# Start-up loads, first-projection pacing and deferred row scaling in layer A

A Trainium2 kernel in Tile, reviewed for correctness before it was run.

## The reference

~~~python
import math
import jax, jax.numpy as jnp
from jax import lax
import numpy as np
D_MODEL = 2048
BATCH = 1
SEQ = 256
DEPTH = 2
N_A_LAYERS = DEPTH // 2
N_B_LAYERS = DEPTH - N_A_LAYERS
MLA_HEADS = 16
Q_LORA = 512
KV_LORA = 512
QK_NOPE = 128
QK_ROPE = 64
V_HEAD = 128
ROPE_THETA = 10000.0
ATTN_Q_BLOCK = 128
MOBA_HEADS = 16
MOBA_HEAD = D_MODEL // MOBA_HEADS
MOBA_BLOCK = 256
MOBA_TOPK = 3
MOBA_Q_CHUNK = 32
REL_BUCKETS = 32
REL_MAX_DIST = 128
D_FF = 5632
CONV_WIDTH = 3
EPS = 1e-6
NEG = -1e30
kernel_name = 'hybrid_mla_moba_yoco'
def rms_norm(x, g):
    xf = x.astype(jnp.float32)
    y = xf * lax.rsqrt(jnp.mean(xf * xf, axis=-1, keepdims=True) + EPS)
    return (y * g.astype(jnp.float32)).astype(x.dtype)
def rope(x, pos):
    half = x.shape[-1] // 2
    inv = ROPE_THETA ** (-jnp.arange(half, dtype=jnp.float32) / half)
    ang = (pos.astype(jnp.float32)[..., None] * inv)[:, :, None, :]
    cos, sin = jnp.cos(ang), jnp.sin(ang)
    x1 = x[..., :half].astype(jnp.float32)
    x2 = x[..., half:].astype(jnp.float32)
    return jnp.concatenate([x1 * cos - x2 * sin, x1 * sin + x2 * cos], axis=-1).astype(x.dtype)
def rel_bucket(dist):
    n = jnp.maximum(dist, 0)
    max_exact = REL_BUCKETS // 2
    nf = jnp.maximum(n, 1).astype(jnp.float32)
    large = max_exact + (jnp.log(nf / max_exact) / math.log(REL_MAX_DIST / max_exact)
                         * (REL_BUCKETS - max_exact)).astype(jnp.int32)
    large = jnp.minimum(large, REL_BUCKETS - 1)
    return jnp.where(n < max_exact, n, large)
def causal_dense_attention(q, k, v, scale):
    B, S, H, Dq = q.shape
    nq = S // ATTN_Q_BLOCK
    qb = q.reshape(B, nq, ATTN_Q_BLOCK, H, Dq).transpose(1, 0, 2, 3, 4)
    k_idx = jnp.arange(S)
    def one_block(args):
        i, qblk = args
        logits = jnp.einsum('bqhd,bkhd->bhqk', qblk, k).astype(jnp.float32) * scale
        q_idx = i * ATTN_Q_BLOCK + jnp.arange(ATTN_Q_BLOCK)
        mask = k_idx[None, :] <= q_idx[:, None]
        logits = jnp.where(mask[None, None], logits, NEG)
        p = jax.nn.softmax(logits, axis=-1).astype(v.dtype)
        return jnp.einsum('bhqk,bkhd->bqhd', p, v)
    out = lax.map(one_block, (jnp.arange(nq), qb))
    return out.transpose(1, 0, 2, 3, 4).reshape(B, S, H, v.shape[-1])
def mla_mixer(xn, pos, w_in, q_norm_g, w_q_up, kv_norm_g, w_kv_up, w_o):
    B, S, _ = xn.shape
    h = xn @ w_in
    c_q, c_kv, k_r = jnp.split(h, [Q_LORA, Q_LORA + KV_LORA], axis=-1)
    q = (rms_norm(c_q, q_norm_g) @ w_q_up).reshape(B, S, MLA_HEADS, QK_NOPE + QK_ROPE)
    q = jnp.concatenate([q[..., :QK_NOPE], rope(q[..., QK_NOPE:], pos)], axis=-1)
    kv = (rms_norm(c_kv, kv_norm_g) @ w_kv_up).reshape(B, S, MLA_HEADS, QK_NOPE + V_HEAD)
    k_nope, v = kv[..., :QK_NOPE], kv[..., QK_NOPE:]
    k_r = rope(k_r[:, :, None, :], pos)
    k = jnp.concatenate([k_nope, jnp.broadcast_to(k_r, (B, S, MLA_HEADS, QK_ROPE))], axis=-1)
    o = causal_dense_attention(q, k, v, (QK_NOPE + QK_ROPE) ** -0.5)
    return o.reshape(B, S, MLA_HEADS * V_HEAD) @ w_o
def shared_moba_kv(h, pos, kv_norm_g, w_kv):
    B, S, _ = h.shape
    kv = rms_norm(h, kv_norm_g) @ w_kv
    k, v = jnp.split(kv, 2, axis=-1)
    nb = -(-S // MOBA_BLOCK)
    pad = nb * MOBA_BLOCK - S
    k = jnp.pad(k, ((0, 0), (0, pad), (0, 0))).reshape(B, nb, MOBA_BLOCK, MOBA_HEADS, MOBA_HEAD)
    v = jnp.pad(v, ((0, 0), (0, pad), (0, 0))).reshape(B, nb, MOBA_BLOCK, MOBA_HEADS, MOBA_HEAD)
    k_mean = jnp.mean(k.astype(jnp.float32), axis=2).astype(k.dtype)
    pos_kb = jnp.pad(pos, ((0, 0), (0, pad))).reshape(B, nb, MOBA_BLOCK)
    return k, v, k_mean, pos_kb
def moba_attention_seq(q, kb, vb, kmean, pos_q, pos_kb, bias_hb):
    S, H, Dk = q.shape
    NB = kb.shape[0]
    topk = min(MOBA_TOPK, NB)
    scale = Dk ** -0.5
    nchunk = S // MOBA_Q_CHUNK
    qc = q.reshape(nchunk, MOBA_Q_CHUNK, H, Dk)
    pc = pos_q.reshape(nchunk, MOBA_Q_CHUNK)
    kbT = kb.transpose(2, 0, 1, 3)
    vbT = vb.transpose(2, 0, 1, 3)
    head_ix = jnp.arange(H)
    blk_ix = jnp.arange(NB)
    def one_chunk(args):
        c, qq, pq = args
        t = c * MOBA_Q_CHUNK + jnp.arange(MOBA_Q_CHUNK)
        own = (c * MOBA_Q_CHUNK) // MOBA_BLOCK
        gate = jnp.einsum('qhd,nhd->qhn', qq, kmean).astype(jnp.float32)
        gate = jnp.where((blk_ix < own)[None, None, :], gate, -jnp.inf)
        _, sel = lax.top_k(gate, topk)
        valid = sel < own
        k_sel = kbT[head_ix[None, :, None], sel]
        v_sel = vbT[head_ix[None, :, None], sel]
        p_sel = pos_kb[sel]
        s_sel = jnp.einsum('qhd,qhnld->qhnl', qq, k_sel).astype(jnp.float32) * scale
        s_sel = s_sel + bias_hb[head_ix[None, :, None, None], rel_bucket(pq[:, None, None, None] - p_sel)]
        s_sel = jnp.where(valid[..., None], s_sel, NEG)
        k_own = lax.dynamic_index_in_dim(kb, own, 0, keepdims=False)
        v_own = lax.dynamic_index_in_dim(vb, own, 0, keepdims=False)
        p_own = lax.dynamic_index_in_dim(pos_kb, own, 0, keepdims=False)
        s_own = jnp.einsum('qhd,lhd->qhl', qq, k_own).astype(jnp.float32) * scale
        s_own = s_own + bias_hb[head_ix[None, :, None], rel_bucket(pq[:, None, None] - p_own[None, None, :])]
        causal = (own * MOBA_BLOCK + jnp.arange(MOBA_BLOCK))[None, :] <= t[:, None]
        s_own = jnp.where(causal[:, None, :], s_own, NEG)
        logits = jnp.concatenate([s_sel.reshape(MOBA_Q_CHUNK, H, topk * MOBA_BLOCK), s_own], axis=-1)
        p = jax.nn.softmax(logits, axis=-1).astype(vb.dtype)
        p_s = p[..., :topk * MOBA_BLOCK].reshape(MOBA_Q_CHUNK, H, topk, MOBA_BLOCK)
        p_o = p[..., topk * MOBA_BLOCK:]
        return (jnp.einsum('qhnl,qhnld->qhd', p_s, v_sel)
                + jnp.einsum('qhl,lhd->qhd', p_o, v_own))
    out = lax.map(one_chunk, (jnp.arange(nchunk), qc, pc))
    return out.reshape(S, H, vb.shape[-1])
def moba_mixer(xn, pos, w_q, w_o, rel_bias, kb, vb, kmean, pos_kb):
    B, S, _ = xn.shape
    q = (xn @ w_q).reshape(B, S, MOBA_HEADS, MOBA_HEAD)
    o = jax.vmap(moba_attention_seq, in_axes=(0, 0, 0, 0, 0, 0, None))(
        q, kb, vb, kmean, pos, pos_kb, rel_bias.T)
    return o.reshape(B, S, MOBA_HEADS * MOBA_HEAD) @ w_o
def conv_glu_ffn(xn, w_in, conv_w, conv_b, w_out):
    S = xn.shape[1]
    h = xn @ w_in
    hp = jnp.pad(h, ((0, 0), (CONV_WIDTH - 1, 0), (0, 0)))
    h = sum(hp[:, j:j + S] * conv_w[j] for j in range(CONV_WIDTH)) + conv_b
    gate, up = jnp.split(h, 2, axis=-1)
    return (jax.nn.gelu(gate, approximate=True) * up) @ w_out
def setup_inputs(seed: int = 0) -> dict:
    key = jax.random.key(seed)
    ks = jax.random.split(key, 20)
    f32 = jnp.float32
    def w(k, shape, fan_in):
        return jax.random.normal(k, shape, f32) * (fan_in ** -0.5)
    def gain(k, shape):
        return 1.0 + 0.02 * jax.random.normal(k, shape, f32)
    x = jax.random.normal(ks[0], (BATCH, SEQ, D_MODEL), f32)
    offs = jax.random.randint(ks[1], (BATCH, 1), 0, 1024, dtype=jnp.int32)
    positions = jnp.arange(SEQ, dtype=jnp.int32)[None, :] + offs
    return {
        'x': x,
        'positions': positions,
        'norm_gains': gain(ks[2], (DEPTH, 4, D_MODEL)),
        'a_w_in': w(ks[3], (N_A_LAYERS, D_MODEL, Q_LORA + KV_LORA + QK_ROPE), D_MODEL),
        'a_q_norm': gain(ks[4], (N_A_LAYERS, Q_LORA)),
        'a_w_q_up': w(ks[5], (N_A_LAYERS, Q_LORA, MLA_HEADS * (QK_NOPE + QK_ROPE)), Q_LORA),
        'a_kv_norm': gain(ks[6], (N_A_LAYERS, KV_LORA)),
        'a_w_kv_up': w(ks[7], (N_A_LAYERS, KV_LORA, MLA_HEADS * (QK_NOPE + V_HEAD)), KV_LORA),
        'a_w_o': w(ks[8], (N_A_LAYERS, MLA_HEADS * V_HEAD, D_MODEL), MLA_HEADS * V_HEAD),
        'b_kv_norm': gain(ks[9], (D_MODEL,)),
        'b_w_kv': w(ks[10], (D_MODEL, 2 * MOBA_HEADS * MOBA_HEAD), D_MODEL),
        'b_w_q': w(ks[11], (N_B_LAYERS, D_MODEL, MOBA_HEADS * MOBA_HEAD), D_MODEL),
        'b_w_o': w(ks[12], (N_B_LAYERS, MOBA_HEADS * MOBA_HEAD, D_MODEL), MOBA_HEADS * MOBA_HEAD),
        'rel_bias': 0.1 * jax.random.normal(ks[13], (REL_BUCKETS, MOBA_HEADS), f32),
        'ffn_w_in': w(ks[14], (DEPTH, D_MODEL, 2 * D_FF), D_MODEL),
        'ffn_conv_w': w(ks[15], (DEPTH, CONV_WIDTH, 2 * D_FF), CONV_WIDTH),
        'ffn_conv_b': 0.02 * jax.random.normal(ks[16], (DEPTH, 2 * D_FF), f32),
        'ffn_w_out': w(ks[17], (DEPTH, D_FF, D_MODEL), D_FF),
    }
def reference(x, positions, norm_gains, a_w_in, a_q_norm, a_w_q_up, a_kv_norm, a_w_kv_up, a_w_o,
              b_kv_norm, b_w_kv, b_w_q, b_w_o, rel_bias, ffn_w_in, ffn_conv_w, ffn_conv_b, ffn_w_out):
    h = x
    shared = None
    for layer in range(DEPTH):
        g = norm_gains[layer]
        if layer == N_A_LAYERS:
            shared = shared_moba_kv(h, positions, b_kv_norm, b_w_kv)
        xn = rms_norm(h, g[0])
        if layer < N_A_LAYERS:
            mix = mla_mixer(xn, positions, a_w_in[layer], a_q_norm[layer], a_w_q_up[layer],
                            a_kv_norm[layer], a_w_kv_up[layer], a_w_o[layer])
        else:
            j = layer - N_A_LAYERS
            kb, vb, kmean, pos_kb = shared
            mix = moba_mixer(xn, positions, b_w_q[j], b_w_o[j], rel_bias, kb, vb, kmean, pos_kb)
        h = h + rms_norm(mix, g[1])
        f = conv_glu_ffn(rms_norm(h, g[2]), ffn_w_in[layer], ffn_conv_w[layer],
                         ffn_conv_b[layer], ffn_w_out[layer])
        h = h + rms_norm(f, g[3])
    return h
_drawn_inputs = setup_inputs
def setup_inputs(seed=0):
    import zlib
    import numpy as np
    out = dict(_drawn_inputs(seed))
    spreads = {}
    factors = {'a_q_norm': 3.634, 'b_kv_norm': 4.584}
    for name, (base, spread) in spreads.items():
        noise = np.random.default_rng([zlib.crc32(name.encode()), seed]).standard_normal(out[name].shape)
        drawn = base * np.exp(spread * noise) if base else spread * noise
        out[name] = __import__('jax').numpy.asarray(drawn.astype(out[name].dtype))
    for name, factor in factors.items():
        out[name] = (out[name] * factor).astype(out[name].dtype)
    return out
~~~

## The kernel before

This version passed the check below.

Parts that the change does not touch are left out, as marked.

~~~python
import math
from contextlib import ExitStack
import numpy as np
import concourse.bass as bass
import concourse.tile as tile
from concourse import mybir
from concourse._compat import with_exitstack
from concourse.masks import make_identity
F32 = mybir.dt.float32
F32R = mybir.dt.float32r
BF16 = mybir.dt.bfloat16
I32 = mybir.dt.int32
AF = mybir.ActivationFunctionType
OP = mybir.AluOpType
AX = mybir.AxisListType
P = 128
S = 256
D = 2048
KB = D // P
H = 16
NOPE, ROPE, VH, HD = 128, 64, 128, 128
LORA = 512
LKB = LORA // P
FF = 5632
NF = FF // P
EPS = 1e-6
NEG = -1e30
BUCKETS, MAXD = 32, 128
NK = 384
WT = 1024
WARM0, WARM1 = 10, 6
ORDER = np.arange(P).reshape(P // 2, 2).T.reshape(P)
def _consts():
    half = ROPE // 2
    inv = (np.float32(10000.0) ** (-np.arange(half, dtype=np.float32) / np.float32(half))).astype(np.float32)
    ex = BUCKETS // 2
    thr = [-3e38] + [float(b) for b in range(1, ex)]
    thr += [float(math.ceil(ex * (MAXD / ex) ** ((b - ex) / (BUCKETS - ex)) - 1e-9)) for b in range(ex, BUCKETS)]
    q = np.arange(P)[:, None]
    k = np.arange(P)[None, :]
    diag = np.where(k <= q, 0.0, NEG).astype(np.float32)[ORDER][:, ORDER]
    mask = np.concatenate([diag, np.zeros((P, P), np.float32), diag], axis=1)
    c = np.zeros((P, NK + half + 1), np.float32)
    c[:, :NK] = mask
    c[:, NK:NK + half] = inv[None, :]
    c[:, NK + half] = np.tile(np.array(thr, np.float32), P // BUCKETS)
    return c
@with_exitstack
def hybrid(ctx: ExitStack, tc: tile.TileContext, a: dict, out: bass.AP):
    nc = tc.nc
    cst = ctx.enter_context(tc.tile_pool(name="cst", bufs=1))
    big = ctx.enter_context(tc.tile_pool(name="big", bufs=30))
    wp = ctx.enter_context(tc.tile_pool(name="wp", bufs=3))
    tmp = ctx.enter_context(tc.tile_pool(name="tmp", bufs=2))
    psum = ctx.enter_context(tc.tile_pool(name="psum", bufs=8, space=bass.MemoryType.PSUM))
# ... lines 56 to 60 left out
    def bank():
        return psum.tile([P, 512], F32, tag="ps", name=nm("ps"))
    def slot(dt, s):
        return big.tile([P, WT], dt, tag="big", name=nm(s))
# ... lines 65 to 70 left out
    def rows(v):
        return v.rearrange("p (t b a) -> p t b a", a=2, b=P // 2)
    def t1(shape, dt, tag, bufs=2):
        return tmp.tile(shape, dt, tag=tag, bufs=bufs, name=nm(tag))
    def k2():
        return t1([P, 512], F32, "k2", 8)
    def split_hi(hi, src, g=None):
        nc.scalar.activation(hi, src, AF.Copy, scale=1.0 if g is None else g)
    def split_lo(lo, src, hi, g=None):
        if g is None:
            nc.vector.tensor_tensor(lo, src, hi.bitcast(F32), op=OP.subtract)
        else:
            nc.vector.scalar_tensor_tensor(lo, src, g, hi.bitcast(F32), op0=OP.mult, op1=OP.subtract)
    def split(hi, lo, src, g=None):
        split_hi(hi, src, g)
        split_lo(lo, src, hi, g)
    def parts(n, s):
        hi = [by_k(slot(F32R, s + "h")) for _ in range(n // 4)]
        lo = [by_k(slot(F32R, s + "l")) for _ in range(n // 4)]
        return (lambda kb: hi[kb // 4][:, kb % 4]), (lambda kb: lo[kb // 4][:, kb % 4])
    def pairs(n, s):
        xs = [slot(F32R, s).rearrange("p (k v t) -> p k v t", k=2, v=2) for _ in range(n // 2)]
        return (lambda kb: xs[kb // 2][:, kb % 2, 0]), (lambda kb: xs[kb // 2][:, kb % 2, 1]), xs
    gcol = cst.tile([P, 5 * KB + 2 * LKB], F32, name="gcol")
    nc.sync.dma_start(gcol, a["gcol"])
    def gain(i, kb):
        return gcol[:, i + kb:i + kb + 1]
    G_A, G_F0, G_KV, G_B, G_F1, G_CQ, G_CKV = [KB * i for i in range(6)] + [5 * KB + LKB]
    plan = []
    def want(name, idx, kn, goff=None, n=WT, cn=WT):
        for kb in range(kn):
            src = a[name]
            for i in idx:
                src = src[i]
            gs = [(0, n, None)]
            if goff is not None:
                m = WT // cn
                gs = [(j * cn, (j + 1) * cn, gain(goff, kb * m + j)) for j in range(m)]
            plan.append(((name, *idx, kb), src[kb], n, gs))
    def want_out(name, kn):
        want(name + "_a", (), kn)
        for c in range(2):
            want(name + "_b", (c,), kn // 2)
    def want_ffn(l):
        want("w_ffn_in0", (l,), KB)
        for i in range(NF // 2 - 2):
            want("w_ffn_in1", (l, i), KB // 2)
        want_out(f"w_ffn_out{l}", NF)
    want("w_a_in_kv", (), KB, n=576)
    want("w_a_in_q", (), KB // 2)
    for c in range(2):
        want("w_k_nope", (c,), LKB)
# ... lines 123 to 127 left out
    want_ffn(0)
    want("w_bk0", (), KB, G_KV)
    for n, m, goff in (("w_bk1", 2, G_KV), ("w_bq", 4, G_B)):
        for c in range(m):
            want(n, (c,), KB // 2, goff, cn=512)
    for c in range(2):
        want("w_bv", (c,), KB, G_KV)
    want_out("b_w_o", H)
    want_ffn(1)
    raws, tiles, used = [], [], [0]
    def load_to(i):
        while len(raws) <= min(i, len(plan) - 1):
            _, src, n, _ = plan[len(raws)]
            raw = wp.tile([P, WT], F32, tag="raw", bufs=4, name=nm("raw"))
            nc.sync.dma_start(raw[:, :n], src)
            raws.append(raw)
    jobs = {}
# ... lines 145 to 149 left out
    def prepare_to(end):
        ahead = range(len(tiles), min(end, len(plan)))
        for i in ahead:
            load_to(i)
            hi = wp.tile([P, WT], F32R, tag="whi", bufs=3, name=nm("whi"))
            lo = wp.tile([P, WT], F32R, tag="wlo", bufs=3, name=nm("wlo"))
            for c0, c1, g in plan[i][3]:
                split_hi(hi[:, c0:c1], raws[i][:, c0:c1], g)
            tiles.append((hi, lo))
        run("s0")
        for i in ahead:
            for c0, c1, g in plan[i][3]:
                split_lo(tiles[i][1][:, c0:c1], raws[i][:, c0:c1], tiles[i][0][:, c0:c1], g)
    def weights(*key, end=None):
        k = used[0]
        assert plan[k][0] == key, (plan[k][0], key)
        run("v0")
        prepare_to(k + 1 + min(k, 2) if end is None else end)
        run("v1")
        run("s1")
        load_to(k + 6)
        used[0] += 1
        return tiles[k]
    x0 = parts(KB, "x")
    xraw = [slot(F32, "xraw") for _ in range(4)]
    h = cst.tile([P, 2, D], F32, name="h")
    def load_x(c, j0, j1):
        nc.sync.dma_start(xraw[c][:, j0 * S:j1 * S], a["xT"][c][:, j0 * S:j1 * S])
    def x_raw(kb):
        return xraw[kb // 4][:, (kb % 4) * S:(kb % 4 + 1) * S]
    def split_x_hi(kb):
        split_hi(x0[0](kb), x_raw(kb), gain(G_A, kb))
    def split_x_lo(kb):
        split_lo(x0[1](kb), x_raw(kb), x0[0](kb), gain(G_A, kb))
    def split_x(kb):
        split_x_hi(kb)
        split_x_lo(kb)
    load_x(0, 0, 1)
    load_to(0)
    load_x(0, 1, 2)
    load_to(1)
    load_x(0, 2, 4)
    load_x(1, 0, 4)
    load_to(3)
    epst = cst.tile([P, 1], F32, name="epst")
    nc.vector.memset(epst, EPS)
    zero = cst.tile([P, 512], BF16, name="zero")
    nc.vector.memset(zero, 0.0)
    ident = cst.tile([P, P], F32, name="ident")
    make_identity(nc, ident)
    ones = cst.tile([P, P], F32, name="ones")
    nc.gpsimd.memset(ones, 1.0)
    con = cst.tile([P, NK + ROPE // 2 + 1], F32, name="con")
    mask = con[:, :NK]
    posc_i = cst.tile([P, 2], I32, name="posc_i")
    rel = cst.tile([P, 2, H], F32, name="rel")
    nc.gpsimd.memset(rel, 0.0)
    def load_small():
        nc.sync.dma_start(con, a["consts"])
        nc.sync.dma_start(posc_i, a["positions"].rearrange("o (t p) -> p (o t)", p=P))
        for kg in range(4):
            nc.gpsimd.dma_start(rel[kg * 32:(kg + 1) * 32, 0], a["rel_bias"])
            nc.gpsimd.dma_start(rel[kg * 32 + 1:(kg + 1) * 32, 1], a["rel_bias"][:BUCKETS - 1])
    def keep_warm(n):
        ps = bank()
        for _ in range(n):
            nc.tensor.matmul(ps, zero[:, :P], zero, start=True, stop=True)
    def sqrt_ready():
        junk = t1([P, 1], F32, "tot", 4)
        nc.scalar.activation(junk, epst, AF.Sqrt)
    sqrt_ready()
    keep_warm(WARM0)
    split_x(0)
    def rstd_of(ssq, width, n):
        tot = t1([P, 2], F32, "tot", 4)
        nc.vector.tensor_reduce(tot, ssq, axis=AX.X, op=OP.add)
        sd = t1([P, 2], F32, "sd", 4)
        nc.scalar.activation(sd, tot, AF.Sqrt, bias=epst, scale=1.0 / width)
        r = t1([P, 2], F32, n, 2)
        nc.vector.reciprocal(r, sd)
        return r
    def square_sum(src, acc):
        junk = k2()
        nc.scalar.activation(junk[:, :src.shape[-1]], src, AF.Square, accum_out=acc)
    def transpose_pair(src, ps):
        for j in range(2):
            for t in range(2):
                nc.tensor.transpose(ps[:, j * S + t * P:j * S + (t + 1) * P], src[:, t, j * P:(j + 1) * P], ident)
    def split_pair(ps, kb, pr, goff):
        def pieces():
            if goff is None:
                xs = pr[2][kb // 2]
                yield xs[:, :, 0], xs[:, :, 1], by_k(ps), None
            else:
                for j in range(2):
                    yield pr[0](kb + j), pr[1](kb + j), ps[:, j * S:(j + 1) * S], gain(goff, kb + j)
        return (lambda: [split_hi(hi, src, g) for hi, _, src, g in pieces()]), (lambda: [split_lo(lo, src, hi, g) for hi, lo, src, g in pieces()])
    def diag_rows(r):
        dg = k2()[:, :S]
        for t in range(2):
            nc.vector.tensor_scalar(dg[:, t * P:(t + 1) * P], ident, r[:, t:t + 1], None, op0=OP.mult)
        return dg
    def bcast_rows(dg):
        ps = bank()
        nc.tensor.matmul(ps[:, :S], ones, woven(dg), start=True, stop=True)
        rb = t1([P, 2, S], F32, "rb", 1)
        for j in range(2):
            defer(0, "v1", lambda j=j: nc.vector.tensor_copy(rb[:, j], ps[:, :S]))
        return rb
    def mode_b(pss, w, x, kb, kn):
        xh, xl = woven(x[0](kb)), woven(x[1](kb))
        ops = [(w[0], xh), (w[1], xh), (w[0], xl)]
        for o, (wt, xt) in enumerate(ops):
            for i in range(8):
                nc.tensor.matmul(pss[i // 2][:, (i % 2) * S:(i % 2 + 1) * S], wt[:, i * P:(i + 1) * P], xt,
                                 start=kb == 0 and o == 0 and i % 2 == 0, stop=kb == kn - 1 and o == 2, skip_group_check=True)
    def mode_a(pss, w, offs, cn, x, k0, kn, ts=(0, 1)):
        wh, wl = (t[:, :2 * cn].rearrange("p (a c b) -> p c b a", a=2, c=2) for t in w)
        for t in ts:
            for j, cs in enumerate(offs):
                kb = k0 + j
                xh = x[0](kb)[:, t * P:(t + 1) * P]
                xl = x[1](kb)[:, t * P:(t + 1) * P]
                for o, (xt, wt) in enumerate(((xh, wh), (xh, wl), (xl, wh))):
                    for i, c in enumerate(cs):
                        nc.tensor.matmul(pss[t][i][:, :cn], xt, wt[:, c], start=kb == 0 and o == 0, stop=kb == kn - 1 and o == 2)
    HALVES, EACH = [(0, 1)], [(0,), (1,)]
    def group_b(key, x, kn, step=None):
        pss = [bank() for _ in range(4)]
        for kb in range(kn):
            if step is not None:
                step(kb)
            mode_b(pss, weights(*key, kb), x, kb, kn)
        return pss
    def group_p(key, x, kn, step=None):
        pss = None
        for kp in range(kn // 2):
            if step is not None:
                step(kp)
            w = weights(*key, kp)
            if pss is None:
                pss = [bank() for _ in range(4)]
            for j in range(2):
                kb = kp * 2 + j
                both = woven(x[2][kp][:, j].rearrange("p v t -> p (v t)"))
                def high():
                    for i in range(4):
                        nc.tensor.matmul(pss[i], w[0][:, (j * 4 + i) * P:(j * 4 + i + 1) * P], both, start=kb == 0, stop=kb == kn - 1, skip_group_check=True)
                def low():
                    for i in range(4):
                        nc.tensor.matmul(pss[i][:, :S], w[1][:, (j * 4 + i) * P:(j * 4 + i + 1) * P], woven(x[0](kb)), start=False, stop=False, skip_group_check=True)
                for f in (high, low) if kb == 0 else (low, high):
                    f()
        return pss
    def group_a(key, x, kn, step=None):
        pss = None
        for kb in range(kn):
            if step is not None:
                step(kb)
            w = weights(*key, kb)
            if pss is None:
                pss = [[bank() for _ in range(2)] for _ in range(2)]
            mode_a(pss, w, HALVES, 512, x, kb, kn)
        return pss
    def out_proj(wname, kn, x, gi, early, step=None):
        ssq = t1([P, 2, 3], F32, "ssqm", 2)
        mg, gr = {}, {}
        def load_g(ci):
            gr[ci] = k2()
            nc.gpsimd.dma_start(gr[ci], a["grow"][gi, ci].partition_broadcast(P))
        def gained(pt, ci, ts=(0, 1)):
            if ci not in mg:
                mg[ci] = by_t(slot(F32, "mg"))
            for t in ts:
                nc.vector.tensor_tensor(mg[ci][:, t], pt[t], gr[ci], op=OP.mult)
        def evac(pt, ci):
            defer(0, "v0", lambda: gained(pt, ci))
            for t in range(2):
                defer(0, "s0", lambda t=t: square_sum(pt[t], ssq[:, t, ci:ci + 1]))
        part = t1([P, 2], F32, "part", 2)
        last = t1([P, 2], F32, "last", 2)
        def partial():
            nc.vector.tensor_reduce(part, ssq, axis=AX.X, op=OP.add)
            nc.vector.tensor_scalar(part, part, 1.0 / D, EPS, op0=OP.mult, op1=OP.add)
        def step_a(kb):
            if step is not None:
                step(kb)
            if kb == kn - 2:
# ... lines 338 to 342 left out
        for ci in range(2, 4):
            pss = [[bank()] for _ in range(2)]
            for kp in range(nt):
                if ci == 2 and kp < 2:
                    evac([pa[t][kp] for t in range(2)], kp)
                if kp == 2:
                    load_g(ci)
                    if ci == 3:
                        evac([pb[t][0] for t in range(2)], 2)
                        defer(0, "s0", sqrt_ready)
                        defer(1, "v1", partial)
                if ci == 2 or kp < nt - 3:
                    mode_a(pss, weights(wname + "_b", ci - 2, kp), EACH, 512, x, kp * 2, kn)
                else:
                    held.append((kp, weights(wname + "_b", ci - 2, kp, end=used[0] + nt - kp)))
            pb = pss
        pl = [pb[t][0] for t in range(2)]
        rs = t1([P, 2], F32, "sd", 4)
        mr = mg, rs, lambda: gained(pl, 3, [1])
        for t in range(2):
            for kp, w in held:
                mode_a(pss, w, EACH, 512, x, kp * 2, kn, ts=[t])
            if t == 1:
                prepare_to(used[0] + 2)
            square_sum(pl[t], last[:, t:t + 1])
            nc.scalar.activation(rs[:, t:t + 1], last[:, t:t + 1], AF.Sqrt, bias=part[:, t:t + 1], scale=1.0 / D)
            nc.vector.reciprocal(rs[:, t:t + 1], rs[:, t:t + 1])
            if t == 0:
                gained(pl, 3, [0])
                early(mr)
        return mr
    UN = 256
    def residual(mr, c0, c1, ts=(0, 1)):
        mg, rs = mr[:2]
        c, o = c0 // 512, c0 % 512
        for t in ts:
            nc.vector.scalar_tensor_tensor(h[:, t, c0:c1], mg[c][:, t, o:o + c1 - c0], rs[:, t:t + 1], h[:, t, c0:c1], op0=OP.mult, op1=OP.add)
    def residual_early(mr):
        for c in range(2):
            residual(mr, c * 512, (c + 1) * 512, [0])
    def norm_T_group(mr, key, goff, step=None, fill=None):
        x = pairs(KB, "x")
        ssq = t1([P, 2, 4], F32, "ssqx", 2)
        def unit_T(u):
            ps = bank()
            transpose_pair(h[:, :, u * UN:(u + 1) * UN], ps)
            return split_pair(ps, u * 2, x, goff)
        if fill is None:
            keep_warm(WARM1)
        else:
            fill()
        residual(mr, 0, UN, [1])
# ... lines 395 to 397 left out
        tr_at = {1: 1, 3: 2, 4: 3, 6: 4, 8: 5, 10: 6, 12: 7}
        sq_at = {2: 0, 3: 1, 5: 2, 6: 3, 8: 4, 9: 5, 10: 6, 11: 7}
        st = {}
        def stp(kb):
            if kb in tr_at:
# ... lines 403 to 474 left out
    def rope_tables():
# ... lines 476 to 478 left out
        posc = cst.tile([P, 2], F32, name="posc")
        nc.vector.tensor_copy(posc, posc_i)
        cs = cst.tile([P, 2, 2, 2, half], F32, name="cs")
# ... lines 482 to 501 left out
        return cs
    def rope_rows(dst, src, t, cs, nh):
        half = ROPE // 2
        s4 = src.rearrange("p (n j e) -> p n j e", j=2, e=half)
# ... lines 506 to 512 left out
    def bias_tables():
        pos_i = k2().bitcast(I32)[:, :S]
        nc.gpsimd.dma_start(pos_i, a["positions"][0].partition_broadcast(P))
        posf = cst.tile([P, S], F32, name="posf")
        nc.vector.tensor_copy(posf, pos_i)
        pk = cst.tile([P, S // 4], F32, name="pk")
        pv = posf.rearrange("p (k g) -> p k g", g=4)
        thr = con[:, NK + ROPE // 2:NK + ROPE // 2 + 1]
        for kg in range(4):
            sl = slice(kg * 32, (kg + 1) * 32)
            nc.vector.tensor_scalar(pk[sl], pv[sl, :, kg], thr[sl], None, op0=OP.add)
        dl = t1([P, H], F32, "dl", 3)
        nc.vector.tensor_tensor(dl, rel[:, 0], rel[:, 1], op=OP.subtract)
        tab = cst.tile([P, 3, 4, H], BF16, name="tab")
        nc.vector.memset(tab, 0.0)
        for part in range(3):
            d16 = t1([P, H], BF16, "d16", 2)
            nc.vector.tensor_copy(d16, dl)
            for kg in range(4):
                sl = slice(kg * 32, (kg + 1) * 32)
                nc.vector.tensor_copy(tab[sl, part, kg], d16[sl])
            if part < 2:
                d2 = t1([P, H], F32, "dl", 3)
                nc.vector.tensor_tensor(d2, dl, d16, op=OP.subtract)
                dl = d2
        return posf, pk, tab
    def bias_steps(tabs, kc):
        posf, pk, _ = tabs
        q0 = 0 if kc < 4 else P
        st = big.tile([P, 8, S], BF16, tag="big", name=nm("step"))
        for j in range(8):
            kk = kc * 8 + j
            nc.gpsimd.tensor_scalar(st[:, j, q0:], posf[:, q0:], pk[:, kk:kk + 1], None, op0=OP.is_ge)
        return st
    def bias_sums(tabs, st, kc):
        tab = tabs[2]
        out = []
        for qt in range(0 if kc < 4 else 1, 2):
            ps = bank()
            for j in range(8):
                for part in range(3):
                    nc.tensor.matmul(ps[:, j * 64:(j + 1) * 64], st[:, j, qt * P:(qt + 1) * P],
                                     tab[:, part].rearrange("p g h -> p (g h)"), start=part == 0, stop=part == 2)
            out.append((ps, qt * P + kc * 32))
        return out
    def bias_evac(bias, sums):
        for ps, col in sums:
            pv3 = ps.rearrange("p (k h) -> p h k", h=H)
            for hh in range(H // 2):
                nc.vector.tensor_tensor(bias[hh][:, :, col:col + 32], pv3[:, hh * 2:(hh + 1) * 2],
                                        mask[:, None, col:col + 32].to_broadcast([P, 2, 32]), op=OP.add)
    def attend_scores(ps, q, k, first, last):
        nc.tensor.matmul(ps[:, :P], q[:, :P], k[:, :P], start=first, stop=last, skip_group_check=True)
        nc.tensor.matmul(ps[:, P:NK], q[:, P:], k, start=False, stop=last, skip_group_check=True)
    SEG = [(0, P), (P, NK)]
    def softmax(ps, scale, mb):
        s, p = k2(), k2()
        nmax, sm, rs = (t1([P, 2], F32, n, 4) for n in ("nmax", "sums", "prs"))
        def scaled():
            nc.vector.scalar_tensor_tensor(s[:, :NK], ps[:, :NK], scale, mb, op0=OP.mult, op1=OP.add)
            for i, (c0, c1) in enumerate(SEG):
                nc.vector.tensor_reduce(nmax[:, i:i + 1], s[:, c0:c1], axis=AX.X, op=OP.max, negate=True)
        def exps():
            for i, (c0, c1) in enumerate(SEG):
                nc.scalar.activation(p[:, c0:c1], s[:, c0:c1], AF.Exp, bias=nmax[:, i:i + 1], accum_out=sm[:, i:i + 1])
        def norm():
            nc.vector.reciprocal(rs, sm)
            for i, (c0, c1) in enumerate(SEG):
                nc.vector.tensor_scalar(p[:, c0:c1], p[:, c0:c1], rs[:, i:i + 1], None, op0=OP.mult)
        defer(1, "v0", scaled)
        defer(1, "s0", exps)
        defer(1, "v1", norm)
        return p
    def attention(scores, mb, scale, groups, r, wname, gi):
        vv = [by_t(slot(F32, "v")) for _ in range(4)]
        o = parts(H, "o")
        pp, pt = {}, {}
        def sc(i):
            ps = bank()
            scores(ps, i)
            pp[i] = softmax(ps, scale, mb(i))
        def tr(i):
            p = pp.pop(i)
# ... lines 596 to 598 left out
            t = pt[i] = k2()
            defer(0, "s0", lambda: nc.scalar.activation(t[:, :NK], ps[:, :NK], AF.Copy))
        def pv(i):
            p = pt.pop(i)
# ... lines 603 to 605 left out
            nc.tensor.matmul(po[:, P:S], vv[i // 4][:, 1, sl], p[:, S:NK], start=False, stop=True)
            defer(0, "s0", lambda: split_hi(o[0](i), po[:, :S]))
            defer(0, "v1", lambda: split_lo(o[1](i), po[:, :S], o[0](i)))
        def put_v(pss, c, kb):
            for cc in range(2) if kb == 0 else ():
                sc_ = [1.0 if r is None else r[:, t:t + 1] for t in range(2)]
                defer(0, "s0", lambda cc=cc, sc_=sc_: nc.scalar.activation(vv[c * 2 + cc][:, 0], pss[0][cc], AF.Copy, scale=sc_[0]))
                defer(0, "v0", lambda cc=cc, sc_=sc_: nc.vector.tensor_scalar(vv[c * 2 + cc][:, 1], pss[1][cc], sc_[1], None, op0=OP.mult))
        todo = [[lambda: sc(0)], [lambda: sc(1)], [lambda: tr(0), lambda: sc(2)], [lambda: pv(0), lambda: tr(1), lambda: sc(3)]]
        left = sum(n for _, n in groups)
        tail = None
        for run_group, n in groups:
            def step(kb, tail=tail, left=left):
                if tail is not None:
                    tail(kb)
                k = kb + len(todo) - left
                if k >= 0:
                    for f in todo[k]:
                        f()
            tail = run_group(step, put_v)
            left -= n
        def step_o(i):
            tail(i)
            if i + 1 < H:
                pv(i + 1)
            if i + 2 < H:
                tr(i + 2)
            if i + 4 < H:
                sc(i + 4)
        return out_proj(wname, H, o, gi, residual_early, step=step_o)
    def layer_a(x):
        lat = [by_t(slot(F32, "lat")) for _ in range(2)]
        krr = t1([P, 2, ROPE], F32, "krr", 1)
        ssx = t1([P, 2, 4], F32, "ssqx", 2)
        def square_x(i):
            t, c = i % 2, i // 2
            square_sum(h[:, t, c * 512:(c + 1) * 512], ssx[:, t, c:c + 1])
        pss = None
        sq_at = {kb: kb - 8 for kb in range(8, KB)}
        for kb in range(KB):
            if kb == 0:
                defer(0, "s0", lambda: split_x_hi(1))
                defer(0, "v1", lambda: split_x_lo(1))
            elif kb < KB - 1:
                split_x(kb + 1)
            if kb in sq_at:
                t, c = sq_at[kb] % 2, sq_at[kb] // 2
                defer(0, "s1", lambda t=t, c=c: square_sum(h[:, t, c * 512:(c + 1) * 512], ssx[:, t, c:c + 1]))
            w = weights("w_a_in_kv", kb)
            if kb < 2:
                load_x(kb + 2, 0, 4)
            if 3 <= kb < 11:
                t, c = (kb - 3) % 2, (kb - 3) // 2
                nc.sync.dma_start(h[:, t, c * 512:(c + 1) * 512], a["x"][t * P:(t + 1) * P, c * 512:(c + 1) * 512])
            if kb == 11:
                load_small()
            if pss is None:
                pss = [[bank(), bank()] for _ in range(2)]
            mode_a(pss, w, HALVES, 288, x, kb, KB)
        def latent_scale(la, ssq):
            rq = rstd_of(ssq, LORA, "rl")
            for t in range(2):
                nc.vector.tensor_scalar(la[:, t], la[:, t], rq[:, t:t + 1], None, op0=OP.mult)
        def latent_T(la, goff):
            pr = parts(LKB, "lat")
            for k0 in range(0, LKB, 2):
                ps = bank()
                transpose_pair(la[:, :, k0 * P:(k0 + 2) * P], ps)
                hi, lo = split_pair(ps, k0, pr, goff)
                defer(0, "s0", hi)
                defer(0, "v1", lo)
            return pr
        ssk = t1([P, 2, 2], F32, "ssql2", 1)
        ssq = t1([P, 2, 1], F32, "ssql", 1)
        r = rstd_of(ssx, D, "rx")
        kvs = ((0, 288), (288, LORA))
        def kv_rows(t, pss=pss):
            for j, (c0, c1) in enumerate(kvs):
                if t == 0:
                    nc.scalar.activation(lat[1][:, 0, c0:c1], pss[0][j][:, :c1 - c0], AF.Copy, scale=r[:, 0:1])
                else:
                    nc.vector.tensor_scalar(lat[1][:, 1, c0:c1], pss[1][j][:, :c1 - c0], r[:, 1:2], None, op0=OP.mult)
            nc.vector.tensor_scalar(krr[:, t], pss[t][1][:, 224:288], r[:, t:t + 1], None, op0=OP.mult)
        def kv_squares(t):
            for j, (c0, c1) in enumerate(kvs):
                square_sum(lat[1][:, t, c0:c1], ssk[:, t, j:j + 1])
        st = {}
        pss = [[bank()] for _ in range(2)]
        for kp in range(KB // 2):
            if kp == 0:
                defer(0, "s0", lambda: kv_rows(0))
                defer(0, "v1", lambda: kv_rows(1))
                defer(1, "s0", lambda: kv_squares(0))
                defer(2, "s0", lambda: kv_squares(1))
                defer(3, "v0", lambda: latent_scale(lat[1], ssk))
            if kp == 4:
                st["ckv"] = latent_T(lat[1], G_CKV)
            if kp == 5:
                defer(0, "v1", lambda: st.update(cs=rope_tables()))
            w = weights("w_a_in_q", kp)
            mode_a(pss, w, EACH, 512, x, kp * 2, KB)
        cs, ckv = st["cs"], st["ckv"]
        def q_rows(pss=pss):
            nc.scalar.activation(lat[0][:, 0], pss[0][0], AF.Copy, scale=r[:, 0:1])
            nc.vector.tensor_scalar(lat[0][:, 1], pss[1][0], r[:, 1:2], None, op0=OP.mult)
        defer(0, "s0", sqrt_ready)
        defer(0, "v0", q_rows)
        for t in range(2):
            defer(1, "s0", lambda t=t: square_sum(lat[0][:, t], ssq[:, t, 0:1]))
        defer(2, "v0", lambda: latent_scale(lat[0], ssq))
        krT = by_k(slot(F32, "krT"))
        nc.gpsimd.memset(krT[:, :2], 0.0)
        qrT = [by_k(slot(F32, "qrT")) for _ in range(2)]
        qT = [by_k(slot(F32, "qT")) for _ in range(4)]
        kT = [by_k(slot(F32, "kT")) for _ in range(4)]
        def kr_rows():
            st["kr"] = t1([P, 2, 2, ROPE], F32, "kr", 1)
            for t in range(2):
                kr = st["kr"][:, t]
                rope_rows(kr[:, 0], krr[:, t], t, cs, 1)
                nc.vector.tensor_copy(kr[:, 1], kr[:, 0])
        def kr_T():
            ps = bank()
            for t in range(2):
                nc.tensor.transpose(ps[:, t * P:(t + 1) * P], st["kr"][:, t].rearrange("p a b -> p (a b)"), ident)
            for j in range(2):
                rows = slice(j * ROPE, (j + 1) * ROPE)
                defer(0, "s0", lambda j=j, rows=rows: nc.scalar.activation(krT[rows, j], ps[rows, :S], AF.Copy))
        def put(dst, j, ps):
            d = woven(dst[j // 2][:, (j % 2) * 2:(j % 2) * 2 + 2].rearrange("p k t -> p (k t)"))
            if j % 2:
                defer(0, "s0", lambda: nc.scalar.activation(d, rows(ps), AF.Copy))
            else:
                defer(0, "v0", lambda: nc.vector.tensor_copy(d, rows(ps)))
        def step_k0(kb):
            if kb == 1:
                defer(0, "v1", kr_rows)
            if kb == 3:
                st["cq"] = latent_T(lat[0], G_CQ)
                kr_T()
        k0 = group_b(("w_k_nope", 0), ckv, LKB, step_k0)
        cq = st["cq"]
        def putter(dst, c, pss):
            def f(kb):
                for j in range(2 * kb, 2 * kb + 2) if kb < 2 else ():
                    put(dst, c * 4 + j, pss[j])
            return f
        k1 = group_b(("w_k_nope", 1), ckv, LKB, putter(kT, 0, k0))
        pq = group_a(("w_q_rope",), cq, LKB, putter(kT, 1, k1))
        qs = [by_t(slot(F32, "qs")) for _ in range(2)]
        qr = [by_t(slot(F32, "qr")) for _ in range(2)]
        def rope_part(i):
            c, t = divmod(i, 2)
            defer(0, "v1", lambda: rope_rows(qr[c][:, t], qs[c][:, t], t, cs, 8))
        def step_q0(kb):
            if kb == 0:
                for c in range(2):
                    defer(0, "s0", lambda c=c: nc.scalar.activation(qs[c][:, 0], pq[0][c], AF.Copy))
                    defer(0, "v0", lambda c=c: nc.vector.tensor_copy(qs[c][:, 1], pq[1][c]))
            if kb in (1, 3):
                rope_part(kb // 2)
        q0 = group_b(("w_q_nope", 0), cq, LKB, step_q0)
        put_q0 = putter(qT, 0, q0)
        def rope_T(c):
            for pr in range(0, 4, 2):
                ps = bank()
                transpose_pair(qr[c][:, :, pr * P:(pr + 2) * P], ps)
                defer(0, "s0", lambda ps=ps, pr=pr: nc.scalar.activation(qrT[c][:, pr:pr + 2], by_k(ps), AF.Copy))
        def scores(ps, i):
            attend_scores(ps, qT[i // 4][:, i % 4], kT[i // 4][:, i % 4], True, False)
            attend_scores(ps, qrT[i // 8][:, (i // 2) % 4], krT[:, i % 2], False, True)
        def run_v0(step, put_v):
            def stp(kb):
# ... lines 779 to 781 left out
                step(kb)
            v0 = group_a(("w_v", 0), ckv, LKB, stp)
            return lambda kb: put_v(v0, 0, kb)
        def run_q1(step, put_v):
            def stp(kb):
# ... lines 787 to 790 left out
        def run_v1(step, put_v):
            v1 = group_a(("w_v", 1), ckv, LKB, step)
            return lambda kb: put_v(v1, 1, kb)
        groups = [(run_v0, LKB), (run_q1, LKB), (run_v1, LKB)]
        return attention(scores, lambda i: mask, (NOPE + ROPE) ** -0.5, groups, None, "a_w_o", 0)
    def layer_b(mr, tabs, steps0):
        first = {}
        bias = [slot(F32, "bias").rearrange("p (h k) -> p h k", h=2) for _ in range(H // 2)]
        def fill():
            first["sums"] = bias_sums(tabs, steps0, 0)
        x, st, k0 = norm_T_group(mr, ("w_bk0",), None, lambda kb: defer(0, "v1", lambda: bias_evac(bias, first["sums"])) if kb == 1 else None, fill)
        r = st["r"]
        qT = [by_k(slot(F32, "qT")) for _ in range(4)]
        kT = [by_k(slot(F32, "kT")) for _ in range(4)]
# ... lines 805 to 807 left out
        def rb2():
            return rows(st["rb"].rearrange("p a b -> p (a b)"))
        def put(dst, j, ps):
            defer(0, "v0", lambda: nc.vector.tensor_tensor(heads(dst, j), rows(ps), rb2(), op=OP.mult))
        def put_pair(dst, j, pss):
            cross = k2()
            for q in range(2):
                sl = slice(q * S, (q + 1) * S)
                defer(0, "s0", lambda q=q, sl=sl: nc.scalar.activation(cross[:, sl], pss[q][:, S:], AF.Copy))
                defer(0, "v1", lambda q=q, sl=sl: nc.vector.tensor_tensor(cross[:, sl], pss[q][:, :S], cross[:, sl], op=OP.add))
            defer(1, "v0", lambda: nc.vector.tensor_tensor(heads(dst, j), rows(cross), rb2(), op=OP.mult))
        def put_first(kb):
            if kb < 4:
# ... lines 821 to 827 left out
        for name, dst, m, g0 in (("w_bk1", kT, 2, 2), ("w_bq", qT, 4, 0)):
            for c in range(m):
                def step(kp, prev=prev, now=now):
                    prev(kp)
                    for kc, at in enumerate((4, 6, 12, 20, 28, 36, 44), 1):
                        if now + kp == at - 4:
                            live[kc] = bias_steps(tabs, kc)
                        if now + kp == at:
                            live[kc] = bias_sums(tabs, live[kc], kc)
                            defer(0, "v1", lambda kc=kc: bias_evac(bias, live.pop(kc)))
                prev = put_group(dst, g0 + c, group_p((name, c), x, KB, step))
                now += KB // 2
        def scores(ps, i):
            attend_scores(ps, qT[i // 4][:, i % 4], kT[i // 4][:, i % 4], True, True)
# ... lines 842 to 926 left out
def build(arrays):
    import concourse.bacc as bacc
    nc = bacc.Bacc("TRN2", target_bir_lowering=False, num_devices=1)
    aps = {n: nc.dram_tensor(f"in_{n}", v.shape, mybir.dt.from_np(v.dtype), kind="ExternalInput").ap() for n, v in arrays.items()}
    out = nc.dram_tensor("out_0", (S, D), F32, kind="ExternalOutput").ap()
# ... lines 932 to 943 left out
~~~

## The change

The change shortens the head of the kernel. The first activation chunks and the gain columns go out on the scalar DMA queue, beside the weight loads on the sync queue. Weight splitting starts at a gentler pace, and the `x` splits become deferred jobs placed between the weight splits.
The row statistic of `x` leaves the critical path. The KV latent is evacuated unscaled, and its RMS norm uses an epsilon multiplied by mean(x²)+EPS, which gives the same result algebraically. Only the rope key rows and the query latent still take the factor `r`, once it is ready. Rope tables move earlier, and `mode_a` consumes the low weight half last.

~~~diff
--- before.py
+++ after.py
@@ -27,9 +27,9 @@
 NEG = -1e30
 BUCKETS, MAXD = 32, 128
 NK = 384
 WT = 1024
-WARM0, WARM1 = 10, 6
+WARM0, WARM1 = 9, 6
 ORDER = np.arange(P).reshape(P // 2, 2).T.reshape(P)
 def _consts():
     half = ROPE // 2
     inv = (np.float32(10000.0) ** (-np.arange(half, dtype=np.float32) / np.float32(half))).astype(np.float32)
@@ -91,9 +91,8 @@
     def pairs(n, s):
         xs = [slot(F32R, s).rearrange("p (k v t) -> p k v t", k=2, v=2) for _ in range(n // 2)]
         return (lambda kb: xs[kb // 2][:, kb % 2, 0]), (lambda kb: xs[kb // 2][:, kb % 2, 1]), xs
     gcol = cst.tile([P, 5 * KB + 2 * LKB], F32, name="gcol")
-    nc.sync.dma_start(gcol, a["gcol"])
     def gain(i, kb):
         return gcol[:, i + kb:i + kb + 1]
     G_A, G_F0, G_KV, G_B, G_F1, G_CQ, G_CKV = [KB * i for i in range(6)] + [5 * KB + LKB]
     plan = []
@@ -172,10 +171,10 @@
         return tiles[k]
     x0 = parts(KB, "x")
     xraw = [slot(F32, "xraw") for _ in range(4)]
     h = cst.tile([P, 2, D], F32, name="h")
-    def load_x(c, j0, j1):
-        nc.sync.dma_start(xraw[c][:, j0 * S:j1 * S], a["xT"][c][:, j0 * S:j1 * S])
+    def load_x(c, j0, j1, q=nc.sync):
+        q.dma_start(xraw[c][:, j0 * S:j1 * S], a["xT"][c][:, j0 * S:j1 * S])
     def x_raw(kb):
         return xraw[kb // 4][:, (kb % 4) * S:(kb % 4 + 1) * S]
     def split_x_hi(kb):
         split_hi(x0[0](kb), x_raw(kb), gain(G_A, kb))
@@ -183,14 +182,13 @@
         split_lo(x0[1](kb), x_raw(kb), x0[0](kb), gain(G_A, kb))
     def split_x(kb):
         split_x_hi(kb)
         split_x_lo(kb)
-    load_x(0, 0, 1)
-    load_to(0)
-    load_x(0, 1, 2)
-    load_to(1)
-    load_x(0, 2, 4)
-    load_x(1, 0, 4)
+    load_x(0, 0, 1, nc.scalar)
+    nc.scalar.dma_start(gcol, a["gcol"])
+    for j0, j1 in ((1, 2), (2, 4)):
+        load_x(0, j0, j1, nc.scalar)
+    load_x(1, 0, 4, nc.scalar)
     load_to(3)
     epst = cst.tile([P, 1], F32, name="epst")
     nc.vector.memset(epst, EPS)
     zero = cst.tile([P, 512], BF16, name="zero")
@@ -219,13 +217,17 @@
         nc.scalar.activation(junk, epst, AF.Sqrt)
     sqrt_ready()
     keep_warm(WARM0)
     split_x(0)
-    def rstd_of(ssq, width, n):
+    def rstd_of(ssq, width, n, e=None):
         tot = t1([P, 2], F32, "tot", 4)
         nc.vector.tensor_reduce(tot, ssq, axis=AX.X, op=OP.add)
         sd = t1([P, 2], F32, "sd", 4)
-        nc.scalar.activation(sd, tot, AF.Sqrt, bias=epst, scale=1.0 / width)
+        if e is None:
+            nc.scalar.activation(sd, tot, AF.Sqrt, bias=epst, scale=1.0 / width)
+        else:
+            for t in range(2):
+                nc.scalar.activation(sd[:, t:t + 1], tot[:, t:t + 1], AF.Sqrt, bias=e[:, t:t + 1], scale=1.0 / width)
         r = t1([P, 2], F32, n, 2)
         nc.vector.reciprocal(r, sd)
         return r
     def square_sum(src, acc):
@@ -269,9 +271,9 @@
             for j, cs in enumerate(offs):
                 kb = k0 + j
                 xh = x[0](kb)[:, t * P:(t + 1) * P]
                 xl = x[1](kb)[:, t * P:(t + 1) * P]
-                for o, (xt, wt) in enumerate(((xh, wh), (xh, wl), (xl, wh))):
+                for o, (xt, wt) in enumerate(((xh, wh), (xl, wh), (xh, wl))):
                     for i, c in enumerate(cs):
                         nc.tensor.matmul(pss[t][i][:, :cn], xt, wt[:, c], start=kb == 0 and o == 0, stop=kb == kn - 1 and o == 2)
     HALVES, EACH = [(0, 1)], [(0,), (1,)]
     def group_b(key, x, kn, step=None):
@@ -640,31 +642,31 @@
         def square_x(i):
             t, c = i % 2, i // 2
             square_sum(h[:, t, c * 512:(c + 1) * 512], ssx[:, t, c:c + 1])
         pss = None
-        sq_at = {kb: kb - 8 for kb in range(8, KB)}
+        sq_at = {10: 0, 12: 1, 14: 2, 16: 3, 17: 4, 18: 5, 19: 6, 20: 7}
+        ends = {0: 1, 1: 2, 2: 3, 3: 4, 4: 6, 5: 7, 6: 9}
+        def square_at(i):
+            if i in sq_at:
+                defer(0, "s1", lambda: square_x(sq_at[i]))
         for kb in range(KB):
-            if kb == 0:
-                defer(0, "s0", lambda: split_x_hi(1))
-                defer(0, "v1", lambda: split_x_lo(1))
-            elif kb < KB - 1:
-                split_x(kb + 1)
-            if kb in sq_at:
-                t, c = sq_at[kb] % 2, sq_at[kb] // 2
-                defer(0, "s1", lambda t=t, c=c: square_sum(h[:, t, c * 512:(c + 1) * 512], ssx[:, t, c:c + 1]))
-            w = weights("w_a_in_kv", kb)
-            if kb < 2:
-                load_x(kb + 2, 0, 4)
-            if 3 <= kb < 11:
-                t, c = (kb - 3) % 2, (kb - 3) // 2
+            if kb < KB - 1:
+                defer(0, "s0", lambda kb=kb: split_x_hi(kb + 1))
+                defer(0, "v1", lambda kb=kb: split_x_lo(kb + 1))
+            square_at(kb)
+            w = weights("w_a_in_kv", kb, end=ends.get(kb))
+            if kb in (2, 5):
+                load_x(2 + kb // 5, 0, 4)
+            if 4 <= kb < 12:
+                t, c = (kb - 4) % 2, (kb - 4) // 2
                 nc.sync.dma_start(h[:, t, c * 512:(c + 1) * 512], a["x"][t * P:(t + 1) * P, c * 512:(c + 1) * 512])
             if kb == 11:
                 load_small()
             if pss is None:
                 pss = [[bank(), bank()] for _ in range(2)]
             mode_a(pss, w, HALVES, 288, x, kb, KB)
-        def latent_scale(la, ssq):
-            rq = rstd_of(ssq, LORA, "rl")
+        def latent_scale(la, ssq, e=None):
+            rq = rstd_of(ssq, LORA, "rl", e)
             for t in range(2):
                 nc.vector.tensor_scalar(la[:, t], la[:, t], rq[:, t:t + 1], None, op0=OP.mult)
         def latent_T(la, goff):
             pr = parts(LKB, "lat")
@@ -676,17 +678,28 @@
                 defer(0, "v1", lo)
             return pr
         ssk = t1([P, 2, 2], F32, "ssql2", 1)
         ssq = t1([P, 2, 1], F32, "ssql", 1)
-        r = rstd_of(ssx, D, "rx")
         kvs = ((0, 288), (288, LORA))
         def kv_rows(t, pss=pss):
             for j, (c0, c1) in enumerate(kvs):
                 if t == 0:
-                    nc.scalar.activation(lat[1][:, 0, c0:c1], pss[0][j][:, :c1 - c0], AF.Copy, scale=r[:, 0:1])
+                    nc.scalar.activation(lat[1][:, 0, c0:c1], pss[0][j][:, :c1 - c0], AF.Copy)
                 else:
-                    nc.vector.tensor_scalar(lat[1][:, 1, c0:c1], pss[1][j][:, :c1 - c0], r[:, 1:2], None, op0=OP.mult)
-            nc.vector.tensor_scalar(krr[:, t], pss[t][1][:, 224:288], r[:, t:t + 1], None, op0=OP.mult)
+                    nc.vector.tensor_copy(lat[1][:, 1, c0:c1], pss[1][j][:, :c1 - c0])
+            nc.vector.tensor_copy(krr[:, t], pss[t][1][:, 224:288])
+        def x_scales():
+            tot = t1([P, 2], F32, "tot", 4)
+            nc.vector.tensor_reduce(tot, ssx, axis=AX.X, op=OP.add)
+            nc.vector.tensor_scalar(tot, tot, 1.0 / D, EPS, op0=OP.mult, op1=OP.add)
+            sd = t1([P, 2], F32, "sd", 4)
+            nc.scalar.activation(sd, tot, AF.Sqrt)
+            r = st["r"] = t1([P, 2], F32, "rx", 2)
+            nc.vector.reciprocal(r, sd)
+            st["e"] = t1([P, 2], F32, "tot", 4)
+            nc.vector.tensor_scalar(st["e"], tot, EPS, None, op0=OP.mult)
+            for t in range(2):
+                nc.vector.tensor_scalar(krr[:, t], krr[:, t], r[:, t:t + 1], None, op0=OP.mult)
         def kv_squares(t):
             for j, (c0, c1) in enumerate(kvs):
                 square_sum(lat[1][:, t, c0:c1], ssk[:, t, j:j + 1])
         st = {}
@@ -696,20 +709,21 @@
                 defer(0, "s0", lambda: kv_rows(0))
                 defer(0, "v1", lambda: kv_rows(1))
                 defer(1, "s0", lambda: kv_squares(0))
                 defer(2, "s0", lambda: kv_squares(1))
-                defer(3, "v0", lambda: latent_scale(lat[1], ssk))
-            if kp == 4:
+                defer(2, "v1", lambda: st.update(cs=rope_tables()))
+                defer(4, "s0", sqrt_ready)
+                defer(5, "v1", x_scales)
+                defer(6, "v0", lambda: latent_scale(lat[1], ssk, st["e"]))
+            square_at(KB + kp)
+            if kp == 7:
                 st["ckv"] = latent_T(lat[1], G_CKV)
-            if kp == 5:
-                defer(0, "v1", lambda: st.update(cs=rope_tables()))
             w = weights("w_a_in_q", kp)
             mode_a(pss, w, EACH, 512, x, kp * 2, KB)
-        cs, ckv = st["cs"], st["ckv"]
+        cs, ckv, r = st["cs"], st["ckv"], st["r"]
         def q_rows(pss=pss):
             nc.scalar.activation(lat[0][:, 0], pss[0][0], AF.Copy, scale=r[:, 0:1])
             nc.vector.tensor_scalar(lat[0][:, 1], pss[1][0], r[:, 1:2], None, op0=OP.mult)
-        defer(0, "s0", sqrt_ready)
         defer(0, "v0", q_rows)
         for t in range(2):
             defer(1, "s0", lambda t=t: square_sum(lat[0][:, t], ssq[:, t, 0:1]))
         defer(2, "v0", lambda: latent_scale(lat[0], ssq))
~~~

## The check

The check is the build for the chip, then a run in the instruction-level simulator with its race detector on. The run must end, and the outputs must be finite and agree with the reference within bounds. The ways it can end:

A. it passes
B. a data race: two accesses to the same memory (SBUF, PSUM or DRAM) that nothing orders, a PSUM bank conflict among them
C. a semaphore race: a wait that different increments can meet, or an increment or clear that is not ordered with a wait and can change what the wait sees
D. deadlock or hang: instructions wait on each other for ever, whether the build finds the cycle, the simulator stops, or the run times out
E. NaN or inf turns up in an output or on the way
F. wrong values: finite, but they differ from the reference by more than the check allows
G. a read of memory that was never written or still holds another tile's data, or an access out of bounds
H. the build refuses the kernel: no space, an operand or instruction that the hardware rules do not allow, or a check of the builder such as low-precision accumulation
I. the chip stops the program with an error

## The review, before the run

Semaphores come from Tile, so the risks are trace order, slots, banks and algebra.

**Algebra of the moved scale.** The old latent was r·p / sqrt(r²·Σp²/512 + EPS). Dividing through by r gives p / sqrt(Σp²/512 + EPS/r²). `x_scales` turns `tot` into mean+EPS, which is 1/r², and `st["e"]` is `tot * EPS`. `rstd_of(..., e)` applies it per row half as `bias=e[:, t:t+1]`. This is exact apart from rounding. `krr` is evacuated raw and multiplied once by `r`. `q_rows` still scales by `r`, and the query norm keeps the plain `epst`. No row is scaled twice or left unscaled.

**Order of the deferred jobs.** This place deserves the least trust. With kp=0 at k=16:
- `kv_rows` runs at k=16, and `kv_squares` at 17 and 18.
- `rope_tables` runs at v1 of 18, after `load_small` at kb=11.
- `x_scales` runs at v1 of 21, and `latent_scale` at v0 of 22.
- `latent_T` is traced in the body at kp=7 (k=23).

`lambda: latent_scale(lat[1], ssk, st["e"])` looks `e` up late, after 21 set it. `st["r"]`, `st["cs"]` and `st["ckv"]` all exist at the unpacking after the loop. `kr_rows` reads `krr` at k=25, after its scaling.

**Coverage of `ssx`.** `sq_at` holds keys 10, 12, 14, 16–20 for squares 0–7. Keys 16–20 are reached through `square_at(KB + kp)` for kp 0–4. Square 7 is at s1 of k=20, before the reduce at v1 of 21, so all eight columns are written. Chunk i of `h` is loaded at kb=i+4; the closest pair is chunk 0, loaded at 4 and squared at 10. `i` is a parameter, so the closure does not go stale.

**x chunks.** Chunks 0 and 1 load up front. `2 + kb // 5` gives chunk 2 at kb=2 and chunk 3 at kb=5. Their first splits are traced at kb=7 and kb=11. Splits of kb+1 run at s0 and v1 of `weights(kb)`, before the matmuls of kb+1. Block 0 is split before the loop.

**Weight slots.** `ends` gives at least k+1 for each k, so `tiles[k]` exists. At k=6, `end=9` leaves tiles 6, 7 and 8 in three `whi`/`wlo` slots; tile 8 takes tile 5's slot, whose matmuls are already traced. k=7 falls back to 10.

**Raw slots.** `raw` has four slots and `load_to(k + 6)` runs ahead, as before. Even with the sync queue in strict order, `load_x(2)` waits behind raw 8, which needs raw 4 split, which needs tile 1 released, which needs only x chunk 0. `load_x(3)` behind raw 11 needs raw 7 split and matmul 4, which uses chunk 1. There is no cycle.

**Small tiles.** `tot` has four slots. `e` is held from k=21 to 22, with only the KV `tot` created between. `rx`, `sd` and `rl` fit.

**PSUM.** The four KV banks are evacuated at k=16. At kp=7 two query banks and two transpose banks are live. The order change in `mode_a` keeps `start` on o=0 and `stop` on o=2 with the same three products, so the accumulation group stays well formed.

**DMA and `gcol`.** The Trainium skill's DMA page allows plain copies from the ACT queue. `gcol` is sliced in `want` before its load, but slicing reads nothing, as with `con`. Its DMA is traced before `split_x(0)`, the first reader, and Tile orders the two across queues.

**Remainder.** One fewer warm matmul and the moved `sqrt_ready` change timing only. The square-root arguments are positive. The hidden body of `rope_tables` is the remaining unknown, but it only runs earlier, with its inputs already loaded.

Chances: A 93%, B 1%, C 0.5%, D 1.5%, E 0.5%, F 1.5%, G 1%, H 0.7%, I 0.3%.

Forecast: A

## The result

The version deadlocked.

~~~text
DeadlockException: Deadlock detected!
Tile raw_37_186 (needed by I-187, InstDMACopy from kernel.py::141) is waiting for a slot of tag 'raw' of pool 'wp' (bufs=4); all of that tag's slots are held by raw_25_138, raw_26_140, raw_27_142, raw_34_166.
If the tiles on a line above must be live at the same time, raise bufs= for their tag or give some of them another tag.
  line 952, in kernel: nc = build(arrays)
  line 946, in build: with tile.TileContext(nc) as tc:
~~~

## The repair

A later version passed the same check. Against the failing version:

~~~diff
--- before.py
+++ after.py
@@ -649,19 +649,19 @@
             if i in sq_at:
                 defer(0, "s1", lambda: square_x(sq_at[i]))
         for kb in range(KB):
             if kb < KB - 1:
                 defer(0, "s0", lambda kb=kb: split_x_hi(kb + 1))
                 defer(0, "v1", lambda kb=kb: split_x_lo(kb + 1))
             square_at(kb)
             w = weights("w_a_in_kv", kb, end=ends.get(kb))
             if kb in (2, 5):
-                load_x(2 + kb // 5, 0, 4)
+                load_x(2 + kb // 5, 0, 4, nc.scalar)
             if 4 <= kb < 12:
                 t, c = (kb - 4) % 2, (kb - 4) // 2
                 nc.sync.dma_start(h[:, t, c * 512:(c + 1) * 512], a["x"][t * P:(t + 1) * P, c * 512:(c + 1) * 512])
             if kb == 11:
                 load_small()
             if pss is None:
                 pss = [[bank(), bank()] for _ in range(2)]
             mode_a(pss, w, HALVES, 288, x, kb, KB)
         def latent_scale(la, ssq, e=None):
@@ -689,19 +689,19 @@
             nc.vector.tensor_copy(krr[:, t], pss[t][1][:, 224:288])
         def x_scales():
             tot = t1([P, 2], F32, "tot", 4)
             nc.vector.tensor_reduce(tot, ssx, axis=AX.X, op=OP.add)
             nc.vector.tensor_scalar(tot, tot, 1.0 / D, EPS, op0=OP.mult, op1=OP.add)
             sd = t1([P, 2], F32, "sd", 4)
             nc.scalar.activation(sd, tot, AF.Sqrt)
             r = st["r"] = t1([P, 2], F32, "rx", 2)
             nc.vector.reciprocal(r, sd)
-            st["e"] = t1([P, 2], F32, "tot", 4)
+            st["e"] = cst.tile([P, 2], F32, name="epsr")
             nc.vector.tensor_scalar(st["e"], tot, EPS, None, op0=OP.mult)
             for t in range(2):
                 nc.vector.tensor_scalar(krr[:, t], krr[:, t], r[:, t:t + 1], None, op0=OP.mult)
         def kv_squares(t):
             for j, (c0, c1) in enumerate(kvs):
                 square_sum(lat[1][:, t, c0:c1], ssk[:, t, j:j + 1])
         st = {}
         pss = [[bank()] for _ in range(2)]
         for kp in range(KB // 2):
~~~

## Which parts matter

Each of these was run through the same check:

- only the part of the repair at lines 658 to 658 (from `load_x(2 + kb // 5, 0, 4)`) of the failing version: passed the check
- only the part of the repair at lines 698 to 698 (from `st["e"] = t1([P, 2], F32, "tot", 4)`) of the failing version: deadlocked, as before

## Why

The fault is the second placement of the `x` loads:

`if kb in (2, 5):`
`    load_x(2 + kb // 5, 0, 4)`

It is left on `nc.sync`, together with the slower split pace in `ends`.

**Which tiles the message names.** Count the `nm` names up to the failure, assuming the counter starts at 1 (its definition is left out):
- eight `x` parts, four `xraw`, and raws 0–3 as 13–16
- `tot`, the warm bank, two `lat`, `krr` and `ssqx` as 17–22
- trip kb=0: `whi`, `wlo`, then raws 4–6 as 25, 26, 27, then four banks
- trip kb=1: `whi`, `wlo`, then raw 7 as 34
- trip kb=2: `whi`, `wlo`, then raw 8 as 37

All five numbers in the message fit. The waiter is the load of raw 8, issued by `load_to(k + 6)` in trip 2. The holders are raws 4–7.

**Code order.**
1. Trip 2: the load of raw 8 on sync (the waiter, I-187).
2. Trip 2: `load_x(2)` on sync, the first write of `xraw[2]`.
3. Trip 3: the split of raw 3, and `split_x_hi(4)`, the first write of `x0`'s second high tile.
4. Trip 4: `ends` gives `4: 6`, so raw 4 is split only here.

**The cycle.**
- Raw 8 needs a slot, the first of which raw 4 gives up at step 4.
- On ScalarE, that split stands behind `split_x_hi(4)` of step 3.
- `x0` and `xraw` both come from `slot`, so both carry tag `big`, whose tiles are first written in code order. `split_x_hi(4)` must therefore wait its turn behind `xraw[2]`.
- `load_x(2)`, which writes `xraw[2]`, stands behind raw 8 on sync.

Tag `big` has 30 slots and few are written by then, so the matter is turn, not space. Raw 7 already holds a slot, so raw 3 has been released. The stall therefore lies after the trip-3 weight split and before the trip-4 one, where `split_x_hi(4)` stands.

**Why the old version passed.** There `load_x(2)` and `load_x(3)` came in trips 0 and 1, behind raws 6 and 7. Those needed raws 2 and 3, split in trips 1 and 2 under `k + 1 + min(k, 2)`. All of that precedes the first write of the second high `x0` tile in trip 3. The new version moved `load_x(2)` behind raw 8 and moved the split of raw 4 to trip 4, past that write.

**The repair.** Passing `nc.scalar` at line 658 takes `load_x(2)` out from behind raw 8. `xraw[2]` takes its slot, `split_x_hi(4)` follows, raw 4 is split and raw 8 loads. Run alone, this part passed. It removes the wait and does not merely quiet the check.

By the same count, `load_x(3)` closes no cycle: raw 11 needs raw 7, split in trip 6, before the third high `x0` tile is first written in trip 7. Repairing only the trip-2 call was not run.

Moving `st["e"]` to `cst` has nothing to do with the fault. Alone it deadlocked as before, and the version without it passed.

**Not settled.** The message names the waiter and the holders, not the other links of the cycle. The sync link is supported by the one-line run. The turn in tag `big` is read from the code and from Tile's rules. That the waiting `split_x_hi(4)` holds back the split of raw 4 on ScalarE is inferred from the code order and the deadlock. No run isolates either.

## On a chip

Nothing reaches a chip, because the exception is raised inside `build` as the TileContext closes, so there is no program to run. The wait for a turn in tag `big` belongs to the builder's slot assignment, and nothing shown says how a hand-placed version of the same order would behave on silicon.

## The review in hindsight

The review walked the right chain and stopped before the links that close it: "`load_x(2)` waits behind raw 8, which needs raw 4 split, which needs tile 1 released, which needs only x chunk 0. [...] There is no cycle."

It followed only the data that raw 4's split needs. It did not ask what stands before that split on ScalarE, nor whether those instructions could get their slots.

`ends` puts the split in trip 4, and the deferred `split_x_hi(kb + 1)` of trip 3 stands ahead of it. That call makes the first write of a new `x0` tile. `parts` and `xraw` both call `slot`, which is `tag="big"`, so this write must follow `xraw[2]`, written by the very `load_x(2)` under study. All these lines were printed. The review also checked slot counts tag by tag but never the order of first writes in `big`.

Its finding that `e` is safe in the `tot` tag stands: the version that passed with line 658 alone kept it there.

## What to carry to other kernels

When a load is moved in the code or a consumer is delayed, list for every shared tag the order of first writes, and check each one against the queue it is issued on. A tag with free slots can still block a tile whose turn comes after a write that is stuck in a queue. A load that must take its turn early should not be issued behind a prefetch whose slot is freed only by work that stands behind the first write of a tile whose turn comes after the load's; here, moving it to another queue was enough.
